# A change to a kernel

A Trainium2 kernel in raw Bass. Each change is traced through the code before it is run; then its result is given, and at the end why.

## The inputs

From the reference program:

~~~python
D_MODEL = 1024
BATCH = 1
SEQ = 1024
DEPTH = 2
GRID_W = 64
CTX_LEN = 256
N_MIXERS = 3
Q_BLOCK = 128
ROPE_THETA = 10000.0
NORM_EPS = 1e-6
GQA_HEAD_DIM = 128
GQA_HEADS = D_MODEL // GQA_HEAD_DIM
GQA_KV_HEADS = GQA_HEADS // 4
GQA_GROUP = GQA_HEADS // GQA_KV_HEADS
GQA_WIDTH = GQA_HEADS * GQA_HEAD_DIM
GQA_KV_WIDTH = GQA_KV_HEADS * GQA_HEAD_DIM
GQA_PROJ = 2 * GQA_WIDTH + 2 * GQA_KV_WIDTH
NA_HEAD_DIM = 64
NA_HEADS = D_MODEL // NA_HEAD_DIM
NA_WIDTH = NA_HEADS * NA_HEAD_DIM
NA_KH = 8
NA_KW = 16
NA_PROJ = 4 * NA_WIDTH
MLA_HEADS = 8
MLA_Q_LORA = 512
MLA_KV_LORA = 256
MLA_NOPE = 128
MLA_ROPE = 64
MLA_V = 128
MLA_WIDTH = MLA_HEADS * MLA_V
MLA_PROJ = MLA_Q_LORA + MLA_KV_LORA + MLA_ROPE + MLA_WIDTH
kernel_name = 'hybrid_gqa_natten_mla_prefix_dit'
_drawn_inputs = setup_inputs
def setup_inputs(seed: int = 0) -> dict:
    key = jax.random.key(seed)
    ks = jax.random.split(key, 24)
    f32 = jnp.float32
    D = D_MODEL
    n_a = len(range(0, DEPTH, N_MIXERS))
    n_b = len(range(1, DEPTH, N_MIXERS))
    n_c = len(range(2, DEPTH, N_MIXERS))
    def dense(k, shape):
        return jax.random.normal(k, shape, f32) * shape[-2] ** -0.5
    def gain(k, shape):
        return 1.0 + 0.05 * jax.random.normal(k, shape, f32)
    return {
        'x': jax.random.normal(ks[0], (BATCH, SEQ, D), f32),
        'c': jax.random.normal(ks[1], (BATCH, D), f32),
        'ctx': jax.random.normal(ks[2], (BATCH, CTX_LEN, D), f32),
        'c_ctx': jax.random.normal(ks[3], (D,), f32),
        'mod_w': 0.5 * dense(ks[4], (DEPTH, D, 3 * D)),
        'mod_b': 0.01 * jax.random.normal(ks[5], (DEPTH, 3 * D), f32),
        'norm_g': gain(ks[6], (DEPTH, D)),
        'final_g': gain(ks[7], (D,)),
        'ga_w_in': dense(ks[8], (n_a, D, GQA_PROJ)),
        'ga_q_g': gain(ks[9], (n_a, GQA_HEAD_DIM)),
        'ga_k_g': gain(ks[10], (n_a, GQA_HEAD_DIM)),
        'ga_w_out': dense(ks[11], (n_a, GQA_WIDTH, D)),
        'na_w_in': dense(ks[12], (n_b, D, NA_PROJ)),
        'na_rpb': 0.1 * jax.random.normal(ks[13], (n_b, NA_HEADS, 2 * NA_KH - 1, 2 * NA_KW - 1), f32),
        'na_w_out': dense(ks[14], (n_b, NA_WIDTH, D)),
        'mla_w_in': dense(ks[15], (n_c, D, MLA_PROJ)),
        'mla_q_g': gain(ks[16], (n_c, MLA_Q_LORA)),
        'mla_kv_g': gain(ks[17], (n_c, MLA_KV_LORA)),
        'mla_w_uq': dense(ks[18], (n_c, MLA_Q_LORA, MLA_HEADS * (MLA_NOPE + MLA_ROPE))),
        'mla_w_ukv': dense(ks[19], (n_c, MLA_KV_LORA, MLA_HEADS * (MLA_NOPE + MLA_V))),
        'mla_w_out': dense(ks[20], (n_c, MLA_WIDTH, D)),
    }
def setup_inputs(seed=0):
    import zlib
    import numpy as np
    out = dict(_drawn_inputs(seed))
    spreads = {}
    factors = {'ctx': 3.382, 'mod_b': 8.0, 'norm_g': 8.0, 'ga_q_g': 8.0, 'ga_k_g': 8.0, 'na_rpb': 8.0}
    for name, (base, spread) in spreads.items():
        noise = np.random.default_rng([zlib.crc32(name.encode()), seed]).standard_normal(out[name].shape)
        drawn = base * np.exp(spread * noise) if base else spread * noise
        out[name] = __import__('jax').numpy.asarray(drawn.astype(out[name].dtype))
    for name, factor in factors.items():
        out[name] = (out[name] * factor).astype(out[name].dtype)
    return out
~~~

## The kernel

This version passes the check below. Parts that the changes do not touch are left out, as marked.

~~~python
from contextlib import ExitStack, contextmanager
import numpy as np
import concourse.bass as bass
from concourse import mybir
ALU = mybir.AluOpType
ACT = mybir.ActivationFunctionType
F32 = mybir.dt.float32
F32R = mybir.dt.float32r
AX = mybir.AxisListType.X
P = 128
D = 1024
KT = D // P
NCTX, NLAT = 256, 1024
T = NCTX + NLAT
TT = T // P
CT = NCTX // P
GRID_W = 64
# ... lines 18 to 22 left out
NH, ND = 16, 64
KH, KW = 8, 16
ROWS = NLAT // GRID_W
MASKED = -1e30
BIAS_ROWS, BIAS_W = 2 * KH - 1, 2 * GRID_W - 1
STRIPS, HALVES = 4, 2
STRIP_W, KEY_W = GRID_W // STRIPS, 2 * KW
STRIP_KEYS = ROWS * KEY_W
KEY_ROWS = 12
LOCAL = KEY_ROWS * KEY_W
NKEYS = LOCAL + NCTX
# ... lines 34 to 36 left out
PAIRS = NH // 2
UNITS = STRIPS * PAIRS
STEPS = 4 * UNITS
ALL_CHUNKS = [(0, NCTX), (NCTX, 512), (NCTX + 512, 512)]
LAT_CHUNKS = [(NCTX, 512), (NCTX + 512, 512)]
def rope_tables():
# ... lines 43 to 50 left out
    cos[:, NCTX:], sin[:, NCTX:] = np.cos(ang), np.sin(ang) * sign
    return cos, sin
def window_masks():
    return (np.full((NH * KINDS, STRIP_W, P), MASKED, np.float32),
            np.full((NH * KINDS * STRIP_W, BIAS_ROWS * KEY_W), MASKED, np.float32))
# ... lines 56 to 64 left out
class Core:
# ... lines 66 to 70 left out
    def sb(self, name, shape, dt=F32):
        size = int(np.prod(shape[1:])) * 4
        size = (size + 63) // 64 * 64
        for r in self.free:
            if r[0] + size <= r[1]:
                at = r[0]
                r[0] += size
                return self.nc.alloc_sbuf_tensor_at(name, shape, dt, offset=at)
# ... lines 79 to 81 left out
    def sem(self, name):
        self.sems.append(self.nc.alloc_semaphore(name=name))
        return self.sems[-1]
    @contextmanager
    def block(self):
        with self.nc.Block() as block:
            old = self.old_sems
            @block.gpsimd
            def _(pool):
                for sem in old:
                    pool.sem_clear(sem)
            yield block
        for sem in old:
# ... lines 95 to 110 left out
class NormSteps:
    PARTS = [(0, NCTX, 1), (NCTX, NLAT, 0)]
# ... lines 113 to 126 left out
    def spread_inverses(self, pe):
        pe.wait_ge(self.recd, 1)
        for t in range(TT):
            at = t * P + (512 - NCTX if t >= CT else 0)
            last = pe.transpose(self.rb[:, at // 512, at % 512:at % 512 + P],
# ... lines 132 to 152 left out
    def low(self, dve, k):
# ... lines 154 to 158 left out
class FirstWeights:
# ... lines 160 to 163 left out
    def load(self, sp, half):
        cols = slice(half * P, (half + 1) * P)
# ... lines 166 to 174 left out
class SideVectors:
    def __init__(self, c, io, consts, tag, mod, cols, banks, rows, bufs, halves):
        self.io, self.consts, self.mod, self.cols, self.banks = io, consts, mod, cols, banks
        self.row, self.w, self.halves = rows, bufs, halves
        self.loaded = [c.sem(f"wside_loaded{tag}_{i}") for i in range(len(bufs))]
        self.mm, self.rows, self.turned, self.colsd, self.gains = (c.sem(f"{x}{tag}") for x in (
            "side_mm", "side_rows", "side_turned", "side_cols", "side_gains"))
    def load(self, sp, g):
# ... lines 183 to 186 left out
        at = j * D + b * 512
        sp.dma_start(self.w[g % n][:, :, :], self.io["mod_w"][l, half * 512:(half + 1) * 512, at:at + 512]
# ... lines 189 to 199 left out
    def take_row(self, eng, u, copy):
# ... lines 201 to 203 left out
        copy(self.row[u % len(self.row)][:, :], self.banks[u % len(self.banks)][:, :]).then_inc(self.rows, 1)
    def turn(self, pe, u):
        pe.wait_ge(self.rows, u + 1)
# ... lines 207 to 211 left out
    def columns(self, dve, u):
        mod, cols = self.mod, self.cols
        l, j, b = self.halves[u]
        at = KT * j + 4 * b
        dve.wait_ge(self.turned, u + 1)
        dve.tensor_tensor(mod[:, l, at:at + 4, :],
                          self.banks[u % len(self.banks)][:, 0:8].rearrange("p (j s) -> p j s", s=2),
                          cols[:, 24 * l + at:24 * l + at + 4].unsqueeze(2).broadcast_to([P, 4, 2]),
                          ALU.add).then_inc(self.colsd, 1)
        if j == 1:
            dve.wait_ge(self.colsd, u + 1)
            for s in range(2):
                dve.scalar_tensor_tensor(out=mod[:, l, at:at + 4, s], in0=mod[:, l, at:at + 4, s], scalar=1.0,
                                         in1=cols[:, 48 + 8 * l + at - 8:48 + 8 * l + at - 4], op0=ALU.add,
                                         op1=ALU.mult).then_inc(self.gains, 1)
def norm_and_first_projections(c, io, consts, xt, hi, lo, mod, cols, first, wbuf, qk, kd, khi, klo, vhi, vlo, inv, q_split, w):
# ... lines 228 to 233 left out
    with c.scope(AREA_SCRATCH):
# ... lines 235 to 247 left out
        with c.place((40, 80), (148, 156), (192, 200)):
            early = [c.sb(f"wearly_{i}", [P, 4, 512]) for i in range(7)]
# ... lines 250 to 256 left out
        vectors = SideVectors(c, io, consts, "a", mod, cols, [sums, rb], early_rows, early + [side1],
# ... lines 258 to 267 left out
        selector, rows = consts["selector"], work[:, 0, 0:512]
# ... lines 269 to 287 left out
        with c.block() as block:
            @block.sync
            def _(sp):
# ... lines 291 to 304 left out
                sp.dma_start(cos[:, :], io["cos"][:, NCTX:]).then_inc(tabs, 16)
                sp.dma_start(sin[:, :], io["sin"][:, NCTX:]).then_inc(tabs, 16)
                def weights(pair):
# ... lines 308 to 311 left out
                    at = columns(2 * pair)
                    sp.dma_start(raw[:, :, :], w[:, at:at + 256].rearrange("(k p) n -> p k n", p=P)).then_inc(loaded, 16)
                def swap(m):
                    if m < QH:
                        sp.wait_ge(summed, m + 1)
                    else:
                        sp.wait_ge(normed, 3 * (m - QH + 1))
                    for b in range(4):
                        f = b ^ 1
                        sp.dma_start(work[32 * b:32 * b + 32, m % 2, 0:NLAT],
                                     head(m)[32 * f:32 * f + 32, NCTX:]).then_inc(swapped[m % 2], 16)
# ... lines 323 to 325 left out
                for n in range(N):
# ... lines 327 to 336 left out
                    if n < QH:
                        swap(n)
                    if n in (NQK, NQK + 1):
                        swap(n - NQK + QH)
# ... lines 341 to 345 left out
            def _(pe):
# ... lines 347 to 384 left out
                def tile(n):
                    s = n % 2
                    ws = slice(s * P, (s + 1) * P)
# ... lines 388 to 420 left out
                def turn_sums():
                    pe.wait_ge(rows_out, 2)
                    pe.wait_ge(beside.colsd, BESIDE)
                    for b in range(4):
                        groups = 96 if b < CT else 64
                        last = pe.transpose(rb[:, b * P:b * P + groups], rows[0:groups, b * P:(b + 1) * P],
# ... lines 427 to 442 left out
                for t in range(TT):
# ... lines 444 to 448 left out
                    tok = slice(t * P, (t + 1) * P)
# ... lines 450 to 455 left out
            def _(act):
                def high(n):
                    act.wait_ge(loaded, 16 * (n // 2))
                    half = slice((n % 2) * P, (n % 2 + 1) * P)
# ... lines 460 to 494 left out
                for n in range(N):
# ... lines 496 to 502 left out
                    if n == NQK - 1:
                        act.wait_ge(summed, NQK)
                        act.copy(rows[0:64, :], sums[0:64, :]).then_inc(rows_out, 1)
                        act.copy(rows[64:96, 0:NCTX], sums[64:96, 0:NCTX]).then_inc(rows_out, 1)
# ... lines 507 to 523 left out
                act.copy(q_split[0][:, NCTX:NCTX + 512], qk[:, 0, NCTX:NCTX + 512]).then_inc(q0h, 1)
# ... lines 525 to 528 left out
            def _(dve):
                def low(n):
                    half = slice((n % 2) * P, (n % 2 + 1) * P)
                    dve.wait_ge(w_hi, n - 1)
                    dve.tensor_tensor(wlo[:, :, half], raw[:, :, half], whi[:, :, half], ALU.subtract).then_inc(w_lo, 1)
                def rotate(m):
# ... lines 535 to 539 left out
                    dve.tensor_tensor(head(m)[:, NCTX:], head(m)[:, NCTX:], r, ALU.add).then_inc(done, 1)
# ... lines 541 to 567 left out
                for k in range(1, KT):
# ... lines 569 to 571 left out
                    norm.low(dve, k - 1)
                    if k in (2, 3):
                        vectors.columns(dve, k)
                norm.low(dve, KT - 1)
                dve.tensor_scalar(cols[:, 64:65], cols[:, 64:65], HD ** -0.5, None, ALU.mult).then_inc(gains, 1)
                dve.wait_ge(tabs, 32)
                for n in range(N):
                    if 2 <= n < 2 + BESIDE:
                        beside.take_row(dve, n - 2, dve.tensor_copy)
                    if 2 <= n + 1 < N:
                        low(n + 1)
# ... lines 583 to 605 left out
            def _(pool):
# ... lines 607 to 620 left out
                for m in range(NQK):
                    pool.wait_ge(swapped[m % 2], landings(m))
                    pool.tensor_tensor(head(m)[:, NCTX:], head(m)[:, NCTX:], cos[:, :], ALU.mult).then_inc(cosd, 1)
                pool.wait_ge(q0h, 1)
                pool.tensor_tensor(q_split[1][:, NCTX:NCTX + 512], qk[:, 0, NCTX:NCTX + 512], q_split[0][:, NCTX:NCTX + 512],
# ... lines 626 to 641 left out
def bias_space(sp, io, kind, spaced):
    shift = (0, -8, -16)[kind]
    for c in range(STRIP_W):
        k0 = (max(c - 8, 0), c, min(8 + c, 16))[kind]
        at = k0 + shift - c + GRID_W - 1
        sp.dma_start(io["bias_wide"][:, kind, c, :, k0:k0 + KW], io["bias"][:, :, at:at + KW]).then_inc(spaced, 16)
# ... lines 648 to 654 left out
GQA_TILES = [(NCTX + P * j, T) for j in range(NLAT // P)] + [(P * j, NCTX) for j in range(CT)]
# ... lines 656 to 680 left out
def grouped_attention(c, io, consts, qk, khi, klo, vhi, vlo, inv_qk, q_split, wa, w_out):
# ... lines 682 to 686 left out
    with c.scope(AREA_H, (170, 171)):
# ... lines 688 to 704 left out
        pvd, od, gl = c.sem("g_pv"), c.sem("g_out"), c.sem("g_gate_in")
        filled, spaced, tabled = c.sem("bias_filled"), c.sem("bias_spaced"), c.sem("bias_tabled")
        def pt(p):
            q = p % GQA_N
            half = slice((q % 2) * P, (q % 2) * P + P)
# ... lines 710 to 724 left out
        Q0, Q1, QC = (NCTX, 512), (NCTX + 512, 512), (0, NCTX)
# ... lines 726 to 729 left out
        with c.block() as block:
# ... lines 731 to 751 left out
            def _(pe):
                def scores(h, kv, p, k):
# ... lines 754 to 759 left out
                    qs = slice(tok, tok + P)
# ... lines 761 to 772 left out
                def product(h, kv, gr, second, k):
# ... lines 774 to 778 left out
                    if 0 in blocks:
                        at_least(pe, lod, CHUNKS, h, chunk_no(2 * gr + 1, len(key_chunks(q)) - 1))
                        at_least(pe, recd, GQA_GROUPS, h, gr)
                        at_least(pe, od, GQA_GROUPS, h, gr - 1)
# ... lines 783 to 787 left out
                    for t in blocks:
                        vs = slice(kv * HD, (kv + 1) * HD)
# ... lines 790 to 809 left out
            def _(dve):
# ... lines 811 to 828 left out
                def low(h, p, k):
# ... lines 830 to 833 left out
                    blocks = slice(a // P, (a + n) // P)
                    dve.tensor_tensor(lo[:, blocks, :], TB[:, no % 2, 0:n].rearrange("p (b q) -> p b q", q=P),
                                      hi[:, blocks, :], ALU.subtract).then_inc(lod, 1)
                def out(h, gr):
# ... lines 838 to 842 left out
                    dve.tensor_tensor(qk[:, bass.ds(head, 1), tok:tok + 256].rearrange("p a n -> p (a n)"),
                                      O[:, 0:256], inv[:, :], ALU.mult).then_inc(od, 1)
                def body(h, kv, kvp, tail=False):
                    prev = kvp is not None
                    for p in range(TAIL if tail else GQA_N):
# ... lines 848 to 850 left out
                        for k in range(3):
# ... lines 852 to 855 left out
                            if k < len(turns):
                                low(h, q, k)
# ... lines 858 to 909 left out
            def _(pool):
# ... lines 911 to 915 left out
                def gate(h, gr):
# ... lines 917 to 920 left out
                    at_least(pool, od, GQA_GROUPS, h, gr)
# ... lines 922 to 944 left out
def out_and_second_projections(c, io, consts, mod, qk, hi, lo, wa, w1, keys, bias0, w_out, w, w_out1):
# ... lines 946 to 977 left out
    with c.scope():
        ps = c.ps("p2", [P, PSUM_BANKS, 512])
        wl, whd, wld = [c.sem(f"wo_loaded{k}") for k in range(4)], c.sem("wo_hi"), c.sem("wo_lo")
        ohd, old = c.sem("o_hi_done"), c.sem("o_lo_done")
# ... lines 982 to 991 left out
        stored = [c.sem(f"p2_stored{i}") for i in range(3)]
# ... lines 993 to 995 left out
        early, zeroed = c.sem("first_keys_in"), c.sem("bias_zeros")
# ... lines 997 to 999 left out
        def tokens(n):
            return slice(ORDER[n] * P, (ORDER[n] + 1) * P)
        def x_tile(n):
            return hi_x[:, :, tokens(n + 5)] if n < 5 else qk[:, :, tokens(n - 5)]
        def work(n):
            return qk[:, :, tokens(n)]
        def acc(n, b):
            return ps[:, 2 * (n % 2) + b, :]
        def halves(ap, b):
            return ap[:, 4 * b:4 * b + 4, :]
        def banks(n):
            return (6, 7, 3) if n % 2 == 0 else (0, 1, 2)
        SEQ = [(kind, i + x) for i in range(0, KT, 2) for kind in "qg" for x in range(2)] + [("k", i) for i in range(KT)]
        K0 = SEQ.index(("k", 0))
        def lanes(n):
            chunks = ALL_CHUNKS if SEQ[n][0] == "k" else LAT_CHUNKS
            return [(b, a, width) for b, (a, width) in zip(banks(n), chunks)]
        def columns(n):
            kind, i = SEQ[n]
            return {"q": 0, "k": D, "g": 3 * D}[kind] + i * P
        VB = D // 256
        V_RING = (6, 7, 0, 1, 2, 3)
        def v_buffers(i):
            return vw[i % 2]
        def parts(kind):
            return 3 if kind == "k" else 1
        def item(n, j=0):
            return sum(parts(kind) for kind, _ in SEQ[:n]) + j
        def split_item(n, j=0):
            return sum(parts(kind) for kind, _ in SEQ[:n] if kind != "g") + j
# ... lines 1030 to 1036 stand in the diff
            if SEQ[n][0] == "g":
                eng.wait_ge(outg, gates(n + 1))
            else:
                eng.wait_ge(outl, split_item(n + 1))
        def v_stored_by(u):
            return sum(16 if o % TT < CT else 32 for o in range(u % 3, u, 3))
        def strips(ap):
            return ap.rearrange("p (r s c) -> p s r c", s=STRIPS, c=STRIP_W)
        def placed(ap, f):
            return ap.rearrange("p (s f r c) -> p f s r c", s=STRIPS, f=HALVES, c=STRIP_W)[:, f, :, :, :]
        def strip_keys(ap, s):
            return ap.rearrange("p (r w) -> p r w", w=GRID_W)[:, :, FIRST_COL[s]:FIRST_COL[s] + KEY_W]
        with c.block() as block:
            @block.sync
            def _(sp):
                for k in range(4):
                    sp.dma_start(wb_raw[:, k, :], w_out[(4 + k) * P:(5 + k) * P, :]).then_inc(wl[k], 16)
                def x_in(n):
                    t = ORDER[n]
                    src = io["ctx"][0, t * P:(t + 1) * P] if t < CT else io["x"][0, (t - CT) * P:(t - CT + 1) * P]
                    sp.dma_start(x_tile(n), src.rearrange("t (k p) -> t k p", p=P)).then_inc(xl[n % 5], 16)
                def x1_out(n):
                    t = ORDER[n]
                    sp.wait_ge(x1d, n + 1)
                    sp.dma_start(io["x1"][(t - CT) * P:(t - CT + 1) * P, :].rearrange("t (k p) -> t k p", p=P),
                                 x_tile(n)).then_inc(xs[n % 5], 16)
                def first_weights():
                    sp.wait_ge(freed, 1)
                    for n in range(2):
                        half = slice(n * P, (n + 1) * P)
                        sp.dma_start(raw[:, :, half], w[:, half].rearrange("(k p) n -> p k n", p=P)).then_inc(first[n], 16)
                def weights(pair):
                    sp.wait_ge(w2l, 2 * pair)
                    at = columns(2 * pair)
                    sp.dma_start(raw[:, :, :], w[:, at:at + 256].rearrange("(k p) n -> p k n", p=P)).then_inc(loaded, 16)
                def v_weights(i):
                    if i == 0:
                        sp.wait_ge(mm, N)
                        sp.wait_ge(trd, N)
                        for j in range(5):
                            sp.wait_ge(xs[j], 16 * (2 if j < 3 else 1))
                    elif i > 1:
                        sp.wait_ge(vl, i - 1)
                    sp.dma_start(v_buffers(i)[0][:, :, :], w[:, 2 * D + 256 * i:2 * D + 256 * i + 256]
                                 .rearrange("(k p) n -> p k n", p=P)).then_inc(vld[i % 2], 16)
                def store(n, j=0):
                    kind, m = SEQ[n]
                    slot = item(n, j) % 3
                    if kind == "g":
                        sp.wait_ge(outg, gates(n + 1))
                        sp.dma_start(io["gl"][m, :, :], gstage[:, slot, 0:NLAT]).then_inc(stored[slot], 16)
                        return
                    sp.wait_ge(outl, split_item(n, j) + 1)
# ... lines 1090 to 1096 stand in the diff
                                continue
# ... lines 1098 to 1106 stand in the diff
                    from_ = vstage[:, u % 3, :].bitcast(F32).rearrange("p (a n) -> p a n", a=2)
                    if t < CT:
                        sp.dma_start(io["vc"][2 * i:2 * i + 2, :, t, :].rearrange("a p n -> p a n"), from_).then_inc(vst[u % 3], 16)
                        return
                    for x in range(2):
                        row = 2 * (t - CT) + x
                        sp.dma_start(io["vd"][2 * i:2 * i + 2, row % 4, :, row // 4, :].rearrange("a c n -> c a n"),
                                     from_[GRID_W * x:GRID_W * x + GRID_W]).then_inc(vst[u % 3], 16)
                def last_weights(k):
                    if k == 0:
                        sp.wait_ge(mm2, NT)
                        for i in range(3):
                            sp.wait_ge(stored[i], stored_by(ITEMS + (i - ITEMS) % 3))
                    sp.dma_start(w1_raw[:, k, :], w_out1[k * P:(k + 1) * P, :]).then_inc(w1l[k], 16)
                for n in range(5):
                    x_in(n)
                for n in range(N):
                    if n >= 1 and n + 4 < N:
                        sp.wait_ge(trd, n)
                        x_in(n + 4)
                    if n < NLAT // P:
                        x1_out(n)
                first_weights()
                for n in range(NT):
                    if n % 2 == 0 and n // 2 + 1 < NT // 2:
                        weights(n // 2 + 1)
                    for j in range(parts(SEQ[n][0])):
                        store(n, j)
                    if n in (2, 3):
                        v_weights(n - 2)
                    elif n == K0:
                        v_weights(2)
                        v_weights(3)
                def first_inputs():
                    sp.wait_ge(vmm, 3 * TT)
                    sp.wait_ge(vl, 3)
# ... lines 1143 to 1149 stand in the diff
                    if u == 3 * TT:
                        first_inputs()
                    if u % 2 == 1 and u // 2 < KT:
                        last_weights(u // 2)
                for i in range(3):
                    sp.wait_ge(vst[i], v_stored_by(VB * TT + (i - VB * TT) % 3))
                sp.wait_ge(early, 48)
            @block.tensor
            def _(pe):
                def gate_rows(s):
                    if s:
                        pe.wait_ge(gd, 1)
                    for k in range(KT):
                        last = pe.transpose(ps[:, 6 + k // 4, (k % 4) * P:(k % 4 + 1) * P],
                                            mod[:, 0, 16 + k, s:s + 1].broadcast_to([P, P]), consts["ident"][:, :])
                    last.then_inc(gt, 1)
                def turn(n):
                    pe.wait_ge(xnd, n + 1)
                    if n:
                        pe.wait_ge(scd, n)
                    for k in range(KT):
                        last = pe.transpose(ps[:, 4 + k // 4, (k % 4) * P:(k % 4 + 1) * P], work(n)[:, k, :],
                                            consts["ident"][:, :])
                    last.then_inc(trd, 1)
                def step(n):
                    pe.wait_ge(old, n + 1)
# ... lines 1176 to 1178 left out
                    for part in range(2):
                        for b in range(2):
                            cols = slice(512 * b, 512 * b + 512)
# ... lines 1182 to 1200 left out
                def tile(n):
                    s = n % 2
                    ws = slice(s * P, (s + 1) * P)
# ... lines 1204 to 1229 left out
                for i in range(VB):
                    _, vwhi, vwlo = v_buffers(i)
                    pe.wait_ge(vl, i + 1)
                    for t in range(TT):
# ... lines 1234 to 1239 left out
                        tok = slice(t * P, (t + 1) * P)
# ... lines 1241 to 1246 left out
            def _(act):
# ... lines 1248 to 1288 left out
                def high(n):
# ... lines 1290 to 1292 left out
                    half = slice((n % 2) * P, (n % 2 + 1) * P)
                    act.copy(whi[:, :, half], raw[:, :, half]).then_inc(w2h, 1)
                def out(n):
# ... lines 1296 to 1298 left out
                    kind = SEQ[n][0]
                    if kind == "q":
                        slot = item(n) % 3
                        act.wait_ge(stored[slot], stored_by(item(n)))
                        for f, (bank, _, _) in enumerate(lanes(n)):
                            last = act.activation(placed(stage[:, slot, 0:NLAT], f), strips(ps[:, bank, :]), ACT.Copy,
                                                  scale=ND ** -0.5)
                        last.then_inc(outh, 1)
                    elif kind == "k":
                        for j, (bank, _, width) in enumerate(lanes(n)):
                            slot = item(n, j) % 3
                            act.wait_ge(stored[slot], stored_by(item(n, j)))
                            if j == 0:
                                last = act.copy(stage[:, slot, 0:NCTX], ps[:, bank, 0:NCTX])
                            else:
                                for s in range(STRIPS):
                                    last = act.copy(stage[:, slot, 256 * s:256 * s + 256].rearrange("p (r w) -> p r w", w=KEY_W),
                                                    strip_keys(ps[:, bank, :], s))
                            last.then_inc(outh, 1)
                    else:
                        slot = item(n) % 3
                        act.wait_ge(stored[slot], stored_by(item(n)))
                        for f, (bank, _, _) in enumerate(lanes(n)):
                            last = act.activation(placed(gstage[:, slot, 0:NLAT], f), strips(ps[:, bank, :]), ACT.Silu)
# ... lines 1323 to 1346 left out
            def _(dve):
                def o_low(n):
                    dve.wait_ge(ohd, n + 1)
                    dve.tensor_tensor(o_lo[:, :, tokens(n)], qk[:, :, tokens(n)], o_hi[:, n % 2, :, :],
                                      ALU.subtract).then_inc(old, 1)
# ... lines 1352 to 1368 left out
                def low(n):
# ... lines 1370 to 1375 left out
                for n in range(N):
                    residual(n)
                    if n:
                        low(n - 1)
# ... lines 1380 to 1382 left out
                low(N - 1)
                def low2(n):
                    dve.wait_ge(w2h, n + 1)
                    half = slice((n % 2) * P, (n % 2 + 1) * P)
# ... lines 1387 to 1391 left out
                def out_low(n):
                    kind = SEQ[n][0]
                    if kind == "g":
                        return
                    for j in range(parts(kind)):
                        slot = item(n, j) % 3
                        dve.wait_ge(outh, split_item(n, j) + 1)
                        high_, low_ = stage[:, slot, 0:NLAT], stage[:, slot, NLAT:2 * NLAT]
                        bank, _, width = lanes(n)[j]
                        if kind == "q":
                            for f, (bank, _, _) in enumerate(lanes(n)):
                                for s in range(STRIPS):
# ... lines 1404 to 1406 left out
                        elif j == 0:
                            last = dve.tensor_tensor(low_[:, 0:NCTX], ps[:, bank, 0:NCTX], high_[:, 0:NCTX], ALU.subtract)
                        else:
                            for s in range(STRIPS):
# ... lines 1411 to 1430 left out
            def _(pool):
# ... lines 1432 to 1436 left out
                def split(n):
                    half = slice(n * P, (n + 1) * P)
# ... lines 1439 to 1456 left out
                pool.memset(bias0[:, :, 0:NCTX], 0.0).then_inc(zeroed, 1)
                pool.wait_ge(zeroed, 1)
                pool.wait_ge(w1d, KT)
KQ = 2 * STRIP_KEYS + 4 * 256
def neighbourhood_and_out(c, io, consts, keys, bias0, w_hi, w_lo):
    nc = c.nc
    with c.scope((0, 80), (112, 134.5)):
        kc = keys[:, 0:NH * NCTX].rearrange("p (h n) -> p h n", h=NH)
        kq = keys[:, NH * NCTX:].rearrange("p (s n) -> p s n", s=2)
        with c.place((112, 134.5)):
            g = c.sb("gate_in1", [P, 3, 256])
            bias = [bias0, *(c.sb(f"bias_set{i}", [P, HALVES, NKEYS]) for i in (1, 2))]
            prob = c.sb("nprob", [P, 3, NKEYS])
            inv, o = (c.sb(f"n_{x}", [P, 256]) for x in ("inv", "o"))
        vs = c.sb("v_strip", [P, 2, 6, 256], F32R)
        pthi, ptlo = c.sb("npt_hi", [P, 2, 12, P], F32R), c.sb("npt_lo", [P, 2, 12, P], F32R)
        ohi, olo = c.sb("on_hi", [P, 2, PAIRS, 256], F32R), c.sb("on_lo", [P, 2, PAIRS, 256], F32R)
        half = consts["silu_pad"][:, :, :].rearrange("p k n -> p (k n)")
        x, work, gain = c.sb("x_strip", [P, D]), c.sb("x_work", [P, D]), c.sb("final_gain", [P, D])
        nm, sums, rec, ss, root, rinv = (consts["selector"][:, 8 * i:8 * i + 8] for i in range(6))
    with c.scope():
        S, TB = c.ps("nS", [P, 2, 512]), c.ps("nTB", [P, 2, 512])
        O, acc = c.ps("nO", [P, 2, 512]), c.ps("nacc", [P, 2, 512])
        gl, zero = c.sem("gain_in"), c.sem("bias_zeroed")
        qkl, vl = [c.sem(f"qk_in{i}") for i in range(2)], [c.sem(f"v_in{i}") for i in range(2)]
        bl = [c.sem(f"bias_in{i}") for i in range(3)]
        qkd, mxd, expd, recd, td, hid, lod = (c.sem(x_) for x_ in (
            "n_scores", "n_max", "n_exp", "n_recip", "n_turned", "n_pt_hi", "n_pt_lo"))
        pvd, halfd, invd, sumd, gid, od, ohd, old = (c.sem(x_) for x_ in (
# ... lines 1486 to 1491 stand in the diff
        O1 = 4
        TILES = STRIPS * HALVES
        SETS = 3
        def S_(a, n):
            return S[:, :, :].rearrange("p b n -> p (b n)")[:, a:a + n]
        def place(p):
            u = p // 4
            return u // PAIRS, u % PAIRS, (p // 2) % 2, p % 2, u % 2
        def key_pieces(p):
            _, i, a, f, slot = place(p)
            own = NH * NCTX + KQ * slot + STRIP_KEYS * a + P * f
            head = keys[:, NCTX * (2 * i + a):NCTX * (2 * i + a) + NCTX]
            return [(0, 2 * NCTX, bass.AP(tensor=head.tensor, offset=head.offset,
                                          ap=[head.ap[0], [own - NCTX * (2 * i + a), 2], [1, NCTX]])),
                    (2 * NCTX, P, keys[:, own + NCTX:own + NCTX + P])]
        def turns(f, k):
            return [(0, 2, 8 + f), (2, 3, 3 * f)][k]
        def rows(a):
            return slice(64 * a, 64 * a + 64)
        def o_step(p):
            n = p - O1 - 32
            if not 0 <= n < 32 * STRIPS:
                return None
            return n // 16, (n // 8) % 2, n % 8
        def tile_rows(ap, tile):
            return ap.rearrange("(r w) d -> r w d", w=GRID_W)[:, 8 * tile:8 * tile + 8, :]
        END = STEPS + 32 + O1 + 4
        with c.block() as block:
            @block.sync
            def _(sp):
                def bias_in(gr):
                    s, i, a, _, _ = place(2 * gr)
                    if gr >= SETS:
                        sp.wait_ge(mxd, 2 * (gr - SETS) + 2)
                    sp.dma_start(bias[gr % SETS][:, :, NCTX:], io["bias_table"][2 * i + a, KIND[s]]).then_inc(bl[gr % SETS], 16)
                def kq_in(u):
# ... lines 1528 to 1534 stand in the diff
                        sp.wait_ge(pvd, 2 * (u - 2) + 2)
                    for r in range(4):
                        sp.dma_start(vs[KEY_W * r:KEY_W * r + KEY_W, slot, 0:4, :].bitcast(F32),
                                     io["vd"][i, r, FIRST_COL[s]:FIRST_COL[s] + KEY_W]).then_inc(vl[slot], 16)
                    sp.dma_start(vs[:, slot, 4:6, :].bitcast(F32), io["vc"][i]).then_inc(vl[slot], 16)
                    if u >= 3:
                        sp.wait_ge(gid, 2 * (u - 3) + 2)
                    sp.dma_start(g[:, u % 3, :], io["gl"][i, :, s * 256:s * 256 + 256]).then_inc(vl[slot], 16)
                sp.sem_inc(qkl[0], 16)
                sp.sem_inc(bl[0], 16)
                for u in range(UNITS):
                    if u:
                        kq_in(u)
                        bias_in(2 * u)
                    bias_in(2 * u + 1)
                    vg_in(u)
                    if u == PAIRS:
                        sp.dma_start(gain[:, :], io["final_g"].rearrange("(a d) -> a d", a=1).broadcast_to([P, D])).then_inc(gl, 16)
            @block.tensor
            def _(pe):
                def scores(p):
# ... lines 1556 to 1561 stand in the diff
                    q1, q2 = kq[:, slot, at:at + P], kq[:, slot, at + 512:at + 512 + P]
                    for at, n, moving in key_pieces(p):
                        pe.matmul(S_(at, n), q1, moving, start=True, stop=False)
                        last = pe.matmul(S_(at, n), q2, moving, start=False, stop=True)
                    last.then_inc(qkd, 1)
                def turn(p, k):
                    _, _, _, f, _ = place(p)
                    b0, n, _ = turns(f, k)
                    if k == 0:
                        pe.wait_ge(expd, p + 1)
                    if p:
                        pe.wait_ge(lod, 2 * (p - 1) + k + 1)
                    for b in range(n):
                        last = pe.transpose(TB[:, k, b * P:(b + 1) * P], prob[:, p % 3, (b0 + b) * P:(b0 + b + 1) * P],
                                            consts["ident"][:, :])
                    last.then_inc(td, 1)
                def product(gr, second):
                    _, _, a, _, slot = place(2 * gr)
                    hi, lo = (t[:, gr % 2, :, :].rearrange("p j q -> p (j q)") for t in (pthi, ptlo))
                    to = O[:, gr % 2, 0:256]
                    if not second:
                        pe.wait_ge(recd, 2 * gr + 2)
                        if gr >= 2:
                            pe.wait_ge(sumd, gr - 1)
                            pe.wait_ge(invd, gr - 1)
                        for r in range(2):
                            at = (2 * gr + r) % 8
                            pe.transpose(O[:, gr % 2, 256 + r * P:256 + (r + 1) * P],
                                         rec[:, at:at + 1].broadcast_to([P, P]), consts["ident"][:, :])
                        pe.wait_ge(lod, 4 * gr + 4)
                        if gr % 2 == 0:
                            pe.wait_ge(vl[slot], 96 * (gr // 4 + 1))
                    work_ = [[(4, 4, 0, 256), (5, 5, 0, 256), (1, 1, 0, 256)],
                             [(2, 2, 0, 256), (0, 0, 0, P), (3, 3, P, P)]][second]
                    for n, (j, v, at, width) in enumerate(work_):
                        stat = vs[:, slot, v, a * P:(a + 1) * P]
                        first, final = not second and n == 0, second and n == 2
                        pe.matmul(to[:, at:at + width], stat, hi[:, 256 * j + at:256 * j + at + width], start=first, stop=False)
                        last = pe.matmul(to[:, at:at + width], stat, lo[:, 256 * j + at:256 * j + at + width], start=False, stop=final)
                    if second:
                        last.then_inc(pvd, 1)
                def out_project(tile, b, k):
                    s, f = tile // 2, tile % 2
                    if f == 0 and b == 0:
                        pe.wait_ge(old, PAIRS * s + k + 1)
                    if k == 0 and tile:
                        pe.wait_ge(x2d, 2 * (tile - 1) + b + 1)
                    cols = slice(512 * b, 512 * b + 512)
# ... lines 1610 to 1612 left out
                    last = pe.matmul(acc[:, b, :], l, w_hi[:, k, cols], start=False, stop=(k == PAIRS - 1))
# ... lines 1614 to 1627 left out
            def _(act):
# ... lines 1629 to 1641 left out
                def fold(gr):
                    _, _, a, _, _ = place(2 * gr)
                    act.wait_ge(pvd, gr + 1)
                    if gr >= 2:
                        act.wait_ge(od, gr - 1)
                    act.copy(inv[rows(a), :], O[rows(a), gr % 2, 256:512]).then_inc(invd, 1)
                    act.copy(half[rows(a), :], O[rows(1 - a), gr % 2, 0:256]).then_inc(halfd, 1)
# ... lines 1649 to 1661 left out
                for p in range(END):
                    q = p - LAG
                    if p == 4 * PAIRS:
# ... lines 1665 to 1673 left out
                    if done and done[1] == 1 and done[2] == PAIRS - 1:
                        norm(done[0])
                    done = o_step(p - 4)
                    if done and done[1] == 1 and done[2] == PAIRS - 1:
# ... lines 1678 to 1682 left out
            def _(dve):
                def biggest(p):
                    _, _, _, f, _ = place(p)
                    gr = p // 2
                    if f == 0:
                        if gr in (1, 2):
                            dve.wait_ge(zero, gr)
                        dve.wait_ge(bl[gr % SETS], 16 * (gr // SETS + 1))
# ... lines 1691 to 1693 left out
                    dve.tensor_tensor_reduce(out=prob[:, p % 3, :], in0=S_(0, NKEYS), in1=bias[gr % SETS][:, f, :],
# ... lines 1695 to 1699 left out
                def low(p, k):
# ... lines 1701 to 1703 left out
                    to = slice(j, j + 2 * n - 1, 2)
                    dve.tensor_tensor(ptlo[:, p // 2 % 2, to, :], TB[:, k, 0:n * P].rearrange("p (b q) -> p b q", q=P),
                                      pthi[:, p // 2 % 2, to, :], ALU.subtract).then_inc(lod, 1)
                def unite(gr):
                    _, _, a, _, _ = place(2 * gr)
                    dve.wait_ge(halfd, gr + 1)
                    dve.tensor_tensor(half[rows(a), :], O[rows(a), gr % 2, 0:256], half[rows(a), :], ALU.add).then_inc(sumd, 1)
                def residual(tile, b):
                    dve.wait_ge(om, 16 * tile + 8 * b + 8)
                    cols = slice(512 * b, 512 * b + 512)
# ... lines 1714 to 1716 left out
                    dve.wait_ge(rtd, tile + 1)
                    dve.reciprocal(rinv[:, tile:tile + 1], root[:, tile:tile + 1]).then_inc(rcd, 1)
                    dve.wait_ge(rcd, tile + 1)
                    dve.scalar_tensor_tensor(out=work[:, :], in0=x[:, :], scalar=rinv[:, tile:tile + 1], in1=gain[:, :],
                                             op0=ALU.mult, op1=ALU.mult).then_inc(outd, 1)
                for p in range(END):
                    q = p - LAG
                    if p < STEPS:
                        biggest(p)
                    if p > OUT and (p - OUT) % 2 == 1 and (p - OUT) // 2 < STEPS // 2:
                        unite((p - OUT) // 2)
                    if 0 <= q < STEPS:
                        low(q, 0)
                        low(q, 1)
                    if 0 <= p - 1 < STEPS:
                        reciprocal(p - 1)
                    done = o_step(p - 1)
                    if done and done[2] == PAIRS - 1:
                        residual(done[0], done[1])
                    done = o_step(p - 3)
                    if done and done[1] == 1 and done[2] == PAIRS - 1:
                        if done[0] == 0:
                            dve.wait_ge(gl, 16)
                        finish(done[0])
            @block.gpsimd
# ... lines 1742 to 1749 stand in the diff
                    if gr >= 2:
                        pool.wait_ge(od, gr - 1)
                    pool.tensor_tensor(inv[rows(a), :], inv[rows(a), :], g[rows(a), gr // 2 % 3, :], ALU.mult).then_inc(gid, 1)
                    pool.wait_ge(gid, gr + 1)
                    pool.wait_ge(sumd, gr + 1)
                    if a == 0 and gr >= 2:
                        pool.wait_ge(old, gr // 2)
                    pool.tensor_tensor(o[rows(a), :], half[rows(a), :], inv[rows(a), :], ALU.mult).then_inc(od, 1)
                    if a == 1:
                        u = gr // 2
                        pool.wait_ge(od, gr + 1)
                        if s >= 2:
                            pool.wait_ge(om, 32 * (s - 2) + 32)
                        hi, lo = (o_[:, s % 2, i, :].rearrange("p (h r c) -> p r h c", h=2, c=8) for o_ in (ohi, olo))
                        raw = o[:, :].rearrange("p (r h c) -> p r h c", h=2, c=8)
                        pool.tensor_copy(hi, raw).then_inc(ohd, 1)
                        pool.wait_ge(ohd, u + 1)
                        pool.tensor_tensor(lo, raw, hi, ALU.subtract).then_inc(old, 1)
def backbone(nc, io, stop=None):
    with ExitStack() as stack:
        c = Core(nc, stack)
        with c.scope(AREA_CONST):
            consts = {"ident": c.sb("ident", [P, P]), "ones": c.sb("ones", [P, 1]), "eps": c.sb("eps", [P, 1]),
                      "silu_cols": c.sb("silu_cols", [P, 16]), "silu_pad": c.sb("silu_pad", [P, KT, 32]),
                      "lane_sum": c.sb("lane_sum", [P, 2]), "selector": c.sb("selector", [P, 63])}
            mod, cols = c.sb("mod", [P, 2, 24, 2]), c.sb("cols", [P, 66])
            inv = c.sb("qk_inv", [P, QH + KVH, TT])
        def scratch(name, shape):
            return nc.dram_tensor(name, shape, F32).ap()
        io["x1"] = scratch("x1_scratch", [NLAT, D])
# ... lines 1780 to 1786 stand in the diff
        io["gl"] = scratch("gate1_scratch", [KT, P, NLAT])
        with c.scope(AREA_H):
            hi, lo = c.sb("h_hi", [P, KT, T], F32R), c.sb("h_lo", [P, KT, T], F32R)
        with c.scope(AREA_X):
            xt = c.sb("xt", [P, KT, T])
        with c.scope(AREA_QKV):
            qk = c.sb("q_rows", [P, QH, T])
            vhi, vlo = c.sb("v_hi0", [P, TT, 256], F32R), c.sb("v_lo0", [P, TT, 256], F32R)
            khi, klo = c.sb("k_hi0", [P, KVH, T], F32R), c.sb("k_lo0", [P, KVH, T], F32R)
        with c.scope((150, 160)):
            kd = c.sb("k_rows", [P, KVH, T])
        with c.scope(AREA_W):
            wbuf = c.sb("w_raw", [P, KT, 256]), c.sb("w_hi", [P, KT, 256], F32R), c.sb("w_lo", [P, KT, 256], F32R)
        with c.scope((160, 170)):
            q_split = c.sb("qhi", [P, T], F32R), c.sb("qlo", [P, T], F32R)
        with c.scope((171, 203)):
            wa = c.sb("w_out_hi_a", [P, 4, D], F32R), c.sb("w_out_lo_a", [P, 4, D], F32R)
        with c.scope((139.5, 203.5)):
            w1 = c.sb("w_last_hi", [P, KT, D], F32R), c.sb("w_last_lo", [P, KT, D], F32R)
        with c.scope((80, 112)):
            keys = c.sb("keys", [P, NH * NCTX + 2 * KQ], F32R)
        with c.scope((134.5, 139.5)):
            bias0 = c.sb("bias_set0", [P, HALVES, NKEYS])
        ga, na, ga_out, na_out = io["ga_w_in"], io["na_w_in"], io["ga_w_out"], io["na_w_out"]
        steps = [
            lambda: norm_and_first_projections(c, io, consts, xt, hi, lo, mod, cols, FirstWeights(c, "q0", ga, 0, wbuf),
                                               wbuf, qk, kd, khi, klo, vhi, vlo, inv, q_split, ga),
            lambda: grouped_attention(c, io, consts, qk, khi, klo, vhi, vlo, inv, q_split, wa, ga_out),
            lambda: out_and_second_projections(c, io, consts, mod, qk, hi, lo, wa, w1, keys, bias0, ga_out, na, na_out),
            lambda: neighbourhood_and_out(c, io, consts, keys, bias0, *w1),
# ... lines 1817 to 1821 left out
def kernel(**inputs):
# ... lines 1823 to 1833 left out
    io, in_map = {}, {}
    for name, a in arrays.items():
# ... lines 1836 to 1838 left out
        io[name] = nc.dram_tensor(f"in_{name}", a.shape, _mybir.dt.from_np(a.dtype), kind="ExternalInput").ap()
    io["out"] = nc.dram_tensor("out", (1, NLAT, D), F32, kind="ExternalOutput").ap()
# ... lines 1841 to 1843 left out
~~~

## The check

Each version is built for the chip and then run in the instruction-level simulator with its race detector on. The run must end, and the outputs must be finite and agree with the reference within bounds. A version can fail by a data race, a semaphore race, a deadlock, NaN or inf, wrong values, a read of memory that it has not written, or a refusal by the build. The simulator fills memory that was never written with NaN and refuses most reads of bytes that still belong to an earlier tile.

## Change 1, to the kernel above

~~~diff
--- before.py
+++ after.py
@@ -1030,7 +1030,7 @@
         def gates(n):
             return sum(kind == "g" for kind, _ in SEQ[:n])
         ITEMS = item(NT)
-        STORES = [16 * {"q": 8, "k": 4, "g": 1}[kind] for kind, _ in SEQ for _ in range(parts(kind))]
+        STORES = [16 * {"q": 4, "k": 4, "g": 1}[kind] for kind, _ in SEQ for _ in range(parts(kind))]
         def stored_by(i):
             return sum(STORES[o] for o in range(i % 3, i, 3))
         def evicted(eng, n):
@@ -1090,7 +1090,7 @@
                     width = NCTX if kind == "k" and j == 0 else NLAT
                     for low in range(2):
                         for a in range(2):
-                            rows, other = slice(64 * low, 64 * low + 64), slice(64 * (1 - low), 64 * (1 - low) + 64)
+                            rows = slice(64 * low, 64 * low + 64)
                             from_ = stage[64 * a:64 * a + 64, slot, low * NLAT:low * NLAT + width].bitcast(F32)
                             if kind == "k" and j == 0:
                                 sp.dma_start(io["kc"][m, rows, a, :], from_).then_inc(stored[slot], 16)
@@ -1098,9 +1098,6 @@
                             at = 2 * STRIP_KEYS + 256 * a if kind == "q" else STRIP_KEYS * a + 256 * (j - 1)
                             from_ = from_.rearrange("p (s n) -> p s n", s=STRIPS)
                             sp.dma_start(io["kq"][m, :, rows, at:at + 256].rearrange("s p n -> p s n"), from_).then_inc(stored[slot], 16)
-                            if kind == "q":
-                                sp.dma_start(io["kq"][m, :, other, at + 512:at + 768].rearrange("s p n -> p s n"),
-                                             from_).then_inc(stored[slot], 16)
                 def v_store(u):
                     i, t = u // TT, u % TT
                     sp.wait_ge(vout, u + 1)
@@ -1143,7 +1140,7 @@
                     sp.wait_ge(w1g, KT)
                     sp.dma_start(keys[:, 0:NH * NCTX].rearrange("p (i a n) -> p i a n", i=PAIRS, a=2).bitcast(F32),
                                  io["kc"].rearrange("i p a n -> p i a n")).then_inc(early, 16)
-                    sp.dma_start(keys[:, NH * NCTX:NH * NCTX + KQ].bitcast(F32), io["kq"][0, 0]).then_inc(early, 16)
+                    sp.dma_start(keys[:, NH * NCTX:NH * NCTX + KQ - 512].bitcast(F32), io["kq"][0, 0]).then_inc(early, 16)
                     sp.dma_start(bias0[:, :, NCTX:], io["bias_table"][0, KIND[0]]).then_inc(early, 16)
                 for u in range(VB * TT):
                     v_store(u)
@@ -1486,6 +1483,7 @@
             "n_pv", "n_half", "n_inv", "n_summed", "n_gate_inv", "n_gated", "n_o_hi", "n_o_lo"))
         om, xl, x2d, sqd, rtd, rcd, outd, st = (c.sem(x_) for x_ in (
             "l_mm", "x1_in", "x2_half", "x2_squared", "x2_rooted", "x2_recip", "x_out", "x_stored"))
+        swd = c.sem("n_q_swapped")
         LAG = 2
         PV = LAG + 3
         OUT = PV + 1
@@ -1528,7 +1526,7 @@
                     s, i, slot = u // PAIRS, u % PAIRS, u % 2
                     if u >= 2:
                         sp.wait_ge(qkd, 4 * (u - 2) + 4)
-                    sp.dma_start(kq[:, slot, :].bitcast(F32), io["kq"][i, s]).then_inc(qkl[slot], 16)
+                    sp.dma_start(kq[:, slot, 0:KQ - 512].bitcast(F32), io["kq"][i, s]).then_inc(qkl[slot], 16)
                 def vg_in(u):
                     s, i, slot = u // PAIRS, u % PAIRS, u % 2
                     if u >= 2:
@@ -1556,6 +1554,7 @@
                     s, i, a, f, slot = place(p)
                     if p % 4 == 0:
                         pe.wait_ge(qkl[slot], 16 * (p // 8 + 1))
+                        pe.wait_ge(swd, 2 * (p // 4 + 1))
                     if p:
                         pe.wait_ge(mxd, p)
                     at = 2 * STRIP_KEYS + 256 * a + f * P
@@ -1742,8 +1741,21 @@
             def _(pool):
                 for i in range(1, SETS):
                     pool.memset(bias[i][:, :, 0:NCTX], 0.0).then_inc(zero, 1)
+                def swap(u):
+                    pool.wait_ge(qkl[u % 2], 16 * (u // 2 + 1))
+                    at = NH * NCTX + KQ * (u % 2) + 2 * STRIP_KEYS
+                    for low in range(2):
+                        pool.tensor_copy(keys[rows(1 - low), at + 512:at + 1024],
+                                         keys[rows(low), at:at + 512]).then_inc(swd, 1)
+                        pool.wait_ge(swd, 2 * u + low + 1)
+                pool.wait_ge(zero, SETS - 1)
+                swap(0)
                 for gr in range(STEPS // 2):
                     s, i, a, _, slot = place(2 * gr)
+                    if a == 0 and gr // 2 + 1 < UNITS:
+                        if gr:
+                            pool.wait_ge(old, gr // 2)
+                        swap(gr // 2 + 1)
                     pool.wait_ge(invd, gr + 1)
                     if a == 0:
                         pool.wait_ge(vl[slot], 96 * (gr // 4 + 1))
@@ -1780,7 +1792,7 @@
         io["bias_wide"] = scratch("bias_wide_scratch", [NH, KINDS, STRIP_W, BIAS_ROWS, KEY_W])
         io["bias_table"] = scratch("bias_scratch", [NH, KINDS, P, HALVES, LOCAL])
         io["gd"] = scratch("gate_scratch", [KT, P, T])
-        io["kq"] = scratch("kq_scratch", [PAIRS, STRIPS, P, 2 * STRIP_KEYS + 4 * 256])
+        io["kq"] = scratch("kq_scratch", [PAIRS, STRIPS, P, 2 * STRIP_KEYS + 2 * 256])
         io["kc"] = scratch("k_ctx_scratch", [PAIRS, P, 2, NCTX])
         io["vd"] = scratch("v_scratch", [PAIRS, 4, GRID_W, 4, 4 * ND])
         io["vc"] = scratch("v_ctx_scratch", [PAIRS, P, CT, 4 * ND])
~~~

### Trace

1. The diff, hunk by hunk.
 - `STORES`: the q entry goes from 16*8 to 16*4. It feeds `stored_by`.
 - `store`: `other` goes, and so does the q DMA into `at + 512:at + 768`.
 - `first_inputs`: the slot 0 load of `keys` shrinks to `KQ - 512` columns.
 - A new semaphore `swd`.
 - `kq_in`: the load shrinks to `KQ - 512` columns.
 - `scores`: one more PE wait, `swd >= 2 * (p // 4 + 1)`, at each unit's first step.
 - Pool: `swap(u)` makes two `tensor_copy` across partition halves inside `keys`. `swap(0)` runs before the loop and `swap(gr // 2 + 1)` at each even `gr` but the last.
 - `io["kq"]`: the last dim shrinks by 512.

2. Sizes. `ROWS` = 16, `KEY_W` = 32, `STRIP_KEYS` = 512, so `KQ` = 1024 + 1024 = 2048. The scratch row is 1024 + 512 = 1536 and `KQ - 512` = 1536, so both loads match their source. q stores land at 1024 + 256a, ending at 1536; k stores at 512a + 256(j-1) end at 1024. Everything stays inside the smaller row.

3. Store counts. For q, two `low` times two `a` gives 4 DMAs of 16, which is 64 = 16*4. k with j = 0 also makes 4, and k with j > 0 makes 4. Slot waits and the final `stored_by` waits in `last_weights` agree with these counts.

4. Is the swapped data the same as before? Formerly the high part (`low` = 0) went to partitions 0-63 at `at` and to 64-127 at `at + 512`; the low part went the other way. `swap` copies `keys[rows(0), at:at+512]` to `keys[rows(1), at+512:at+1024]`, then rows(1) to rows(0). With `at` = 4096 + 2048*slot + 1024, this covers both heads, 256 columns each. `q2` reads `at + 512` in the same slot, so the values match. Both operands are SBUF and F32R, and the copied numbers are already stored as such. Whether a GpSimd copy may start at different input and output partitions, the Trainium skill does not say; nothing printed forbids it.

5. Are `swap` accesses ordered with the DMA and PE? Take u = 2, slot 0. `kq_in(2)` waits `qkd >= 4`, so scores 0..3 have read the old `q1` and `q2`. Its DMA then raises `qkl[0]` to 32, and `swap(2)` waits `16 * (2 // 2 + 1)` = 32. Its writes to the `q2` area therefore follow the old reads. In the other direction, `kq_in(4)` waits `qkd >= 12`, and scores(8) waited for `swd`, so the reads of `swap(2)` are over. The DMA completion rule of 16 is kept: each slot has its own semaphore and never two loads in flight. For u = 0, `sp.sem_inc(qkl[0], 16)` follows the previous block, which waited `early >= 48`.

6. `swd` values. Pool alone raises it: `swap(0)` to 2, `swap(1)` to 4, `swap(2)` to 6, `swap(31)` to 64. The wait after each copy is `2 * u + low + 1`, which matches. PE wants 2 at p = 0, 4 at p = 4, 6 at p = 8, 64 at p = 124. The counts agree.

7. When can Pool reach each swap? `swap(0)` needs only the two memsets. At `gr` = 0, a = 0, so `swap(1)` comes before any wait of that iteration; it needs `qkl[1] >= 16`. SP issues `kq_in(1)` after `bias_in(1)` and `vg_in(0)`, none of which waits on `mxd`, `pvd` or `gid` that early. So scores 0..7 can be released.
 Next, `swap(2)` stands at the top of `gr` = 2. Pool executes its queue in order, so it must first finish the bodies of `gr` = 0 and `gr` = 1. The body of `gr` = 1 has `pool.wait_ge(sumd, gr + 1)`, that is `sumd >= 2`.

8. Who gives `sumd` = 2? `unite(1)` on DVE, through `.then_inc(self-evident sumd, 1)`; the printed line is `half[rows(a), :], ALU.add).then_inc(sumd, 1)`. The DVE loop calls `unite((p - OUT) // 2)` if `p > OUT and (p - OUT) % 2 == 1`. `LAG` = 2, `PV` = 5, `OUT` = 6. p = 7 gives `unite(0)`; p = 9 gives `unite(1)`. So `sumd` reaches 2 only in trip p = 9.

9. Can DVE reach p = 9 without `swap(2)`? Each trip begins with `if p < STEPS: biggest(p)`, and `STEPS` = 128. Trips 8 and 9 therefore run `biggest(8)` and `biggest(9)` before `unite(1)`. `biggest(8)` reads `S_(0, NKEYS)`, the product of scores(8). Its wait lies in the omitted lines 1691 to 1693, but it consumes those scores, and PE in turn waits `mxd >= p` before each next scores.
 scores(8) has p % 4 = 0, so it now waits `swd >= 2 * (8 // 4 + 1)` = 6. Only `swap(2)` takes `swd` from 4 to 6.

10. The circle, in numbers: PE scores(8) waits `swd >= 6`. Pool raises it in `swap(2)`, behind `gr` = 1's `sumd >= 2`. DVE raises that in `unite(1)` at p = 9, behind `biggest(8)`, which needs scores(8). Could another path break it? `unite(1)` cannot move ahead on DVE, a strict FIFO queue in raw code, and `swap(2)` cannot pass the earlier Pool waits. The added `pool.wait_ge(old, gr // 2)` = 1 is also met only after `gr` = 1's body, so it does not loosen anything.

11. Is the lead short by only one trip, or on every unit? For general u, `swap(u + 1)` needs `unite(2u - 1)` at DVE trip 4u + 5, while scores(4u + 4) must precede `biggest(4u + 4)`. The shortage begins at u = 1 and does not depend on timing. In the previous code Pool lagged PE freely here: the scores waited only for `qkl`, and `kq_in(2)` needed merely `qkd >= 4`.

12. Weighing. Sizes, store counts, data placement and slot reuse all close. The partition-shifting Pool copy is a slight open build risk. The cycle of step 10 arises on every schedule at the third unit, before any output is stored. The forecast is a run that stops with PE, DVE and Pool waiting on each other.

Verdict before the run: it deadlocks (chance of passing: 3 in 100).

### Result

The version deadlocked.

~~~text
DeadlockException: Deadlock detected!
simulate(): machine quiescent with 6 timeline(s) still parked — deadlock:
  Core 0: PE waits for PL, PL waits for ACT, ACT waits for PE.
  Core 0: PE is stuck at I-14008 (EventSemaphore, just before kernel.py:1563): n_q_swapped (Sem157) is 4 and must be >= 6. PL I-19827 (TensorCopy, kernel.py:1748) would add 1, but comes 6 instructions after I-19817, where PL is stuck; 59 more instructions would add to it.
  Core 0: PL is stuck at I-19817 (TensorTensor, kernel.py:1764): n_inv (Sem143) is 1 and must be >= 2. ACT I-17271 (TensorCopy, kernel.py:1646) would add 1, but comes 3 instructions after I-17266, where ACT is stuck; 62 more instructions would add to it.
  Core 0: ACT is stuck at I-17266 (EventSemaphore, just before kernel.py:1639): n_turned (Sem138) is 12 and must be >= 13. PE I-14016 (Matmult, kernel.py:1574) would add 1, but comes 7 instructions after I-14008, where PE is stuck; 243 more instructions would add to it.
  Core 0: SP is stuck at I-13480 (DMACopy, kernel.py:1524): n_max (Sem135) is 8 and must be >= 10. DVE I-20622 (ISA, kernel.py:1693) would add 1, but comes 2 instructions after I-18440, where DVE is stuck; 119 more instructions would add to it.
  Core 0: DVE is stuck at I-18440 (EventSemaphore, just before kernel.py:1693): n_scores (Sem134) is 8 and must be >= 9. PE I-14012 (Matmult, kernel.py:1564) would add 1, but comes 4 instructions after I-14008, where PE is stuck; 119 more instructions would add to it.
~~~

## Trying a fix

Steps 8 to 10 found this circle: PE holds `scores(8)` at `n_q_swapped` 4 of 6. Pool stops in group 1 one wait earlier than named, at `n_inv` 1 of 2, before `sumd`. `swap(u)` must precede group 2u-3, as each preceding group finishes without unit u's scores.

~~~diff
--- before.py
+++ after.py
@@ -1751,10 +1751,9 @@
                 pool.wait_ge(zero, SETS - 1)
                 swap(0)
+                swap(1)
                 for gr in range(STEPS // 2):
                     s, i, a, _, slot = place(2 * gr)
-                    if a == 0 and gr // 2 + 1 < UNITS:
-                        if gr:
-                            pool.wait_ge(old, gr // 2)
-                        swap(gr // 2 + 1)
+                    if a == 1 and gr // 2 + 2 < UNITS:
+                        swap(gr // 2 + 2)
                     pool.wait_ge(invd, gr + 1)
                     if a == 0:
~~~

`swap(u)` now follows group 2u-4, whose `unite` is in DVE trip 4u-1 and needs only scores up to 4u-1. Its load needs `qkd` 4u-4, `pvd` 2u-4 and `gid` 2u-6, all reachable earlier. The `swd` total stays 64, and the load still guards slot reuse. The dropped `old` wait guarded nothing in `keys`. The left-out order of PE and ACT work, and values never yet compared, are the remaining risks. Chance of passing: 86 in 100.

The patched version passed the check.

The run confirms that moving the swaps earlier cures the deadlock with the halved q stores kept; the patched version was not run on a chip. The try's "one wait earlier than named" is false: in group 1, `pool.wait_ge(gid, gr + 1)` stands between the `invd` and `sumd` waits, so it is two earlier. The patch gives up some slack: group 2u-3's gating now queues behind load u. Dropping the `old` wait was not tested alone.

## Why change 1 failed

The rule is in the code and message: an increment queued behind a wait that depends on the waiter never arrives. Before the change `scores` had no direct wait on Pool and depended on its gating work only with a lag. ACT's `fold(2)` waits for `od` at 1, `unite(2)` waits for `fold(2)`, and DVE runs it before `biggest(12)`, which `scores(13)` awaits. Through SP, `vg_in(3)` waits for `gid` at 2 before `kq_in(4)`. A chip would hang too (not run): the Trainium skill states that ScalarE, VectorE and GpSimdE queues are strict FIFO and MATMULs start in program order.

The trace in hindsight. The forecast was right. Steps 8 to 10 decided it. Their `sumd` arm through DVE is a valid cycle, but Pool stops earlier, at `invd >= 2`, through ACT's `fold(1)`. Step 8 misquotes: "`.then_inc(self-evident sumd, 1)`" is `.then_inc(sumd, 1)`. Step 11 is false in "the scores waited only for `qkl`": `scores` also had `pe.wait_ge(mxd, p)`. Its "freely" holds only for the first units, since `fold` waits for `od` from group 2 and `vg_in` waits for `gid` from u = 3. Step 7's "`swap(0)` needs only the two memsets" leaves out the wait for `qkl[0]` at 16, which `sp.sem_inc(qkl[0], 16)` meets. Step 9 inferred DVE's wait from left-out lines; the message confirms `n_scores` must be >= 9. Step 4's doubt about the partition-shifting copy, named again in step 12 as a build risk, is closed for the build and simulator, since the patched version keeps it; the chip is not run.

To carry over. When work feeding an early pipeline stage moves onto an in-order engine that also serves a late stage, compare the step that needs each increment with the step that releases every wait queued before it, counting the pipeline lag.
